# Seven-product FFN down projection: per-pass choice of blocks, a third block in the second half, and evictions deferred into the next group's up projection

A Trainium2 kernel in Tile, reviewed for correctness before it was run.

## The reference

~~~python
import jax, jax.numpy as jnp
from jax import lax
import numpy as np
D_MODEL = 2048
BATCH = 1
SEQ = 256
DEPTH = 2
N_A = DEPTH // 2
N_B = DEPTH - N_A
MIX_W = D_MODEL
MEM_HEADS = 4
MEM_HEAD_DIM = 128
MEM_W = MEM_HEADS * MEM_HEAD_DIM
CHUNK = 128
G_HEADS = 12
G_DIM = 128
G_W = G_HEADS * G_DIM
MLA_HEADS = 12
NOPE_DIM = 128
ROPE_DIM = 64
V_DIM = 128
Q_RANK = 512
KV_RANK = 512
Q_BLOCK = 128
ROPE_THETA = 10000.0
D_FF = 5632
CONV_W = 3
EPS = 1e-6
kernel_name = "yoco_gmlp_mla_memxattn_convffn"
def rmsnorm(x, g):
    x32 = x.astype(jnp.float32)
    y = x32 * lax.rsqrt(jnp.mean(x32 * x32, axis=-1, keepdims=True) + EPS)
    return (y * g.astype(jnp.float32)).astype(x.dtype)
def rope_tables(positions, dtype):
    inv = 1.0 / (ROPE_THETA ** (jnp.arange(0, ROPE_DIM, 2, dtype=jnp.float32) / ROPE_DIM))
    ang = positions.astype(jnp.float32)[..., None] * inv
    return jnp.cos(ang).astype(dtype), jnp.sin(ang).astype(dtype)
def apply_rope(x, cos, sin):
    x1, x2 = jnp.split(x, 2, axis=-1)
    return jnp.concatenate([x1 * cos - x2 * sin, x2 * cos + x1 * sin], axis=-1)
def spatial_gating(z_u, z_v, g_v, w_sp, b_sp):
    B, S, _ = z_u.shape
    u = jax.nn.gelu(z_u, approximate=False)
    v = rmsnorm(jax.nn.gelu(z_v, approximate=False), g_v)
    vb = v.reshape(B, S // CHUNK, CHUNK, G_HEADS, G_DIM)
    w = w_sp * jnp.tril(jnp.ones((CHUNK, CHUNK), w_sp.dtype))
    sv = jnp.einsum('gts,bnsgc->bntgc', w, vb) + b_sp.T[None, None, :, :, None]
    return u * sv.reshape(B, S, G_W)
def mla_attention(q_lat, g_q_lat, w_uq, w_uk, w_uv, c_kv, k_rope, cos, sin):
    B, S, _ = q_lat.shape
    q = (rmsnorm(q_lat, g_q_lat) @ w_uq).reshape(B, S, MLA_HEADS, NOPE_DIM + ROPE_DIM)
    q_nope = q[..., :NOPE_DIM]
    q_rope = apply_rope(q[..., NOPE_DIM:], cos[:, :, None, :], sin[:, :, None, :])
    n_blk = S // Q_BLOCK
    scale = (NOPE_DIM + ROPE_DIM) ** -0.5
    k_pos = jnp.arange(S)
    def to_blocks(t):
        return jnp.moveaxis(t.reshape(B, n_blk, Q_BLOCK, *t.shape[2:]), 1, 0)
    def block(args):
        qn, qr, i = args
        qa = jnp.einsum('bqhn,rhn->bqhr', qn, w_uk)
        s = (jnp.einsum('bqhr,bkr->bhqk', qa, c_kv)
             + jnp.einsum('bqhp,bkp->bhqk', qr, k_rope)).astype(jnp.float32) * scale
        q_pos = i * Q_BLOCK + jnp.arange(Q_BLOCK)
        s = jnp.where(k_pos[None, :] <= q_pos[:, None], s, -jnp.inf)
        p = jax.nn.softmax(s, axis=-1).astype(c_kv.dtype)
        o_lat = jnp.einsum('bhqk,bkr->bqhr', p, c_kv)
        return jnp.einsum('bqhr,rhv->bqhv', o_lat, w_uv)
    o = lax.map(block, (to_blocks(q_nope), to_blocks(q_rope), jnp.arange(n_blk)))
    return jnp.moveaxis(o, 0, 1).reshape(B, S, MLA_HEADS * V_DIM)
def memory_attention(q_m, mem, g_mem, w_mem_kv):
    B, S, _ = q_m.shape
    M = mem.shape[1]
    q = q_m.reshape(B, S, MEM_HEADS, MEM_HEAD_DIM)
    kv = rmsnorm(mem, g_mem) @ w_mem_kv
    k = kv[..., :MEM_W].reshape(B, M, MEM_HEADS, MEM_HEAD_DIM)
    v = kv[..., MEM_W:].reshape(B, M, MEM_HEADS, MEM_HEAD_DIM)
    s = jnp.einsum('bshd,bmhd->bhsm', q, k).astype(jnp.float32) * (MEM_HEAD_DIM ** -0.5)
    p = jax.nn.softmax(s, axis=-1).astype(v.dtype)
    return jnp.einsum('bhsm,bmhd->bshd', p, v).reshape(B, S, MEM_W)
def conv_ffn(h, w_up, cw, cb, w_down):
    S = h.shape[1]
    a = h @ w_up
    ap = jnp.pad(a, ((0, 0), (CONV_W - 1, 0), (0, 0)))
    c = sum(ap[:, k:k + S] * cw[k] for k in range(CONV_W)) + cb
    gate, val = c[..., :D_FF], c[..., D_FF:]
    return (jax.nn.silu(gate) * val) @ w_down
def setup_inputs(seed: int = 0) -> dict:
    key = jax.random.key(seed)
    ks = jax.random.split(key, 26)
    def nrm(k, shape, scale):
        return jax.random.normal(k, shape, jnp.float32) * scale
    def gain(k, shape):
        return 1.0 + 0.05 * jax.random.normal(k, shape, jnp.float32)
    D = D_MODEL
    return {
        "x": nrm(ks[0], (BATCH, SEQ, D), 1.0),
        "mem": nrm(ks[1], (BATCH, 256, D), 1.0),
        "positions": (jnp.arange(SEQ, dtype=jnp.int32)[None, :]
                      + jax.random.randint(ks[2], (BATCH, 1), 0, 1024, dtype=jnp.int32)),
        "g_mix": gain(ks[3], (DEPTH, D)),
        "g_ffn": gain(ks[4], (DEPTH, D)),
        "g_final": gain(ks[5], (D,)),
        "w_in_a": nrm(ks[6], (N_A, D, 2 * G_W + MEM_W), D ** -0.5),
        "g_v": gain(ks[7], (N_A, G_W)),
        "w_sp": nrm(ks[8], (N_A, G_HEADS, CHUNK, CHUNK), CHUNK ** -0.5),
        "b_sp": 1.0 + 0.1 * jax.random.normal(ks[9], (N_A, G_HEADS, CHUNK), jnp.float32),
        "g_kv": gain(ks[10], (D,)),
        "w_kv_a": nrm(ks[11], (D, KV_RANK + ROPE_DIM), D ** -0.5),
        "g_kv_lat": gain(ks[12], (KV_RANK,)),
        "w_in_b": nrm(ks[13], (N_B, D, Q_RANK + MEM_W), D ** -0.5),
        "g_q_lat": gain(ks[14], (N_B, Q_RANK)),
        "w_uq": nrm(ks[15], (N_B, Q_RANK, MLA_HEADS * (NOPE_DIM + ROPE_DIM)), Q_RANK ** -0.5),
        "w_uk": nrm(ks[16], (N_B, KV_RANK, MLA_HEADS, NOPE_DIM), KV_RANK ** -0.5),
        "w_uv": nrm(ks[17], (N_B, KV_RANK, MLA_HEADS, V_DIM), KV_RANK ** -0.5),
        "g_mem": gain(ks[18], (DEPTH, D)),
        "w_mem_kv": nrm(ks[19], (DEPTH, D, 2 * MEM_W), D ** -0.5),
        "w_out": nrm(ks[20], (DEPTH, MIX_W, D), MIX_W ** -0.5),
        "w_ffn_up": nrm(ks[21], (DEPTH, D, 2 * D_FF), D ** -0.5),
        "conv_w": nrm(ks[22], (DEPTH, CONV_W, 2 * D_FF), CONV_W ** -0.5),
        "conv_b": nrm(ks[23], (DEPTH, 2 * D_FF), 0.01),
        "w_ffn_down": nrm(ks[24], (DEPTH, D_FF, D), D_FF ** -0.5),
    }
def reference(x, mem, positions, g_mix, g_ffn, g_final, w_in_a, g_v, w_sp, b_sp,
              g_kv, w_kv_a, g_kv_lat, w_in_b, g_q_lat, w_uq, w_uk, w_uv,
              g_mem, w_mem_kv, w_out, w_ffn_up, conv_w, conv_b, w_ffn_down):
    cos, sin = rope_tables(positions, x.dtype)
    c_kv = None
    k_rope = None
    for l in range(DEPTH):
        if l == N_A:
            kv = rmsnorm(x, g_kv) @ w_kv_a
            c_kv = rmsnorm(kv[..., :KV_RANK], g_kv_lat)
            k_rope = apply_rope(kv[..., KV_RANK:], cos, sin)
        h = rmsnorm(x, g_mix[l])
        if l < N_A:
            z = h @ w_in_a[l]
            main = spatial_gating(z[..., :G_W], z[..., G_W:2 * G_W], g_v[l], w_sp[l], b_sp[l])
            q_m = z[..., 2 * G_W:]
        else:
            j = l - N_A
            z = h @ w_in_b[j]
            main = mla_attention(z[..., :Q_RANK], g_q_lat[j], w_uq[j], w_uk[j], w_uv[j],
                                 c_kv, k_rope, cos, sin)
            q_m = z[..., Q_RANK:]
        mo = memory_attention(q_m, mem, g_mem[l], w_mem_kv[l])
        x = x + jnp.concatenate([main, mo], axis=-1) @ w_out[l]
        x = x + conv_ffn(rmsnorm(x, g_ffn[l]), w_ffn_up[l], conv_w[l], conv_b[l], w_ffn_down[l])
    return rmsnorm(x, g_final)
_drawn_inputs = setup_inputs
def setup_inputs(seed=0):
    import zlib
    import numpy as np
    out = dict(_drawn_inputs(seed))
    spreads = {}
    factors = {'g_v': 3.061,
     'g_kv': 5.241,
     'g_kv_lat': 5.228,
     'g_q_lat': 8.0,
     'g_mem': 8.0,
     'conv_b': 6.249}
    for name, (base, spread) in spreads.items():
        noise = np.random.default_rng([zlib.crc32(name.encode()), seed]).standard_normal(out[name].shape)
        drawn = base * np.exp(spread * noise) if base else spread * noise
        out[name] = __import__('jax').numpy.asarray(drawn.astype(out[name].dtype))
    for name, factor in factors.items():
        out[name] = (out[name] * factor).astype(out[name].dtype)
    return out
~~~

## The kernel before

This version passed the check below.

Parts that the change does not touch are left out, as marked.

~~~python
import math
from contextlib import ExitStack, nullcontext
import concourse.bass as bass
import concourse.tile as tile
from concourse import mybir
from concourse.masks import make_identity
F32 = mybir.dt.float32
F32R = mybir.dt.float32r
I32 = mybir.dt.int32
BF16 = mybir.dt.bfloat16
AF = mybir.ActivationFunctionType
ALU = mybir.AluOpType
AX = mybir.AxisListType
P = 128
D = 2048
S = 256
NB = D // P
GH = 12
GW = GH * 128
MH = 4
MW = 512
FF = 5632
FB = FF // P
QR = 512
KR = 512
ROPE = 64
HALF = ROPE // 2
THETA = 10000.0
EPS = 1e-6
FF_GROUPS = (4, 4, 3)
PLACE = 19
WARM = 7
SEVEN = (3, 5)
BOTH = ((0, 1, 2, 3, 4, 6, 5, 7),) * 2
FIRST = ((0, 1, 2, 3, 4, 5),)
def exact_pieces(value, bits, count):
    pieces, rest = [], value
    for _ in range(count):
        e = math.floor(math.log2(rest)) if rest > 0 else 0
        q = 2.0 ** (e - bits + 1)
        p = math.floor(rest / q) * q
        pieces.append(p)
        rest -= p
        if rest <= 0:
            break
    return pieces
def two_pi_pieces(scale, bits, count):
# ... lines 48 to 51 left out
    out = []
    rest = digits
    for _ in range(count):
        e = 0
        while Fraction(2) ** (e + 1) <= rest:
            e += 1
        while Fraction(2) ** e > rest:
            e -= 1
        q = Fraction(2) ** (e - bits + 1)
        p = (rest // q) * q
        out.append(float(p))
        rest -= p
    return out
class Pending(list):
    def some(self):
        for f in self.pop(0) if self else ():
            f()
    def ask(self, steps, counts):
        for n in counts:
            self.append(steps[:n])
            steps = steps[n:]
        assert not steps
class Turn:
    def __init__(self, nc, p, small, n):
        self.nc, self.p, self.n = nc, p, n
        self.small = small.rearrange("p (b n c) -> p b n c", b=4, c=32)
    def squares(self, first, count):
        src = self.p[:, first * P : (first + count) * P].rearrange("p (n b c) -> p n b c", n=count, b=4)
        self.nc.vector.transpose(self.small[:, :, first : first + count, :].rearrange("p b n c -> p n b c"), src)
    def place(self, q, b):
        lanes = lambda i: slice(32 * i, 32 * i + 32)
        out = self.p[lanes(b)].rearrange("p (n q c) -> p n q c", n=self.n, q=4)[:, :, q, :]
        self.nc.sync.dma_start(out=out, in_=self.small[lanes(q), b])
    def places(self):
        return [lambda q=q, b=b: self.place(q, b) for q in range(4) for b in range(4)]
class Kernel:
    def __init__(self, ctx, tc, t, out):
# ... lines 89 to 92 left out
        pool = lambda name, bufs=1, **k: ctx.enter_context(tc.tile_pool(name=name, bufs=bufs, **k))
# ... lines 94 to 100 left out
    def psum(self, dt=F32):
        return self.ps.tile([P, 512], dt, tag="ps", name=self.uid("ps"))
    def tmp(self, pool, shape, tag, bufs=2, dt=F32):
        return pool.tile(shape, dt, tag=tag, name=self.uid(tag), bufs=bufs)
    def chunk(self, src, nk, ncol, gains=None, twice=False, place=PLACE):
        nc, n = self.nc, nk * ncol
        raw = self.wp.tile([P, 1024], F32, tag="raw", name=self.uid("raw"), bufs=4)
        hi = self.wp.tile([P, 1088], F32R, tag="whi", name=self.uid("whi"), bufs=4)
        lo = self.wp.tile([P, 1088], F32R, tag="wlo", name=self.uid("wlo"), bufs=4)
# ... lines 110 to 129 left out
    def both_halves(self, src, gain):
        nc = self.nc
        raw = self.wp.tile([P, 1024], F32, tag="raw", name=self.uid("raw"), bufs=4)
        hi = self.wp.tile([P, 1088], F32R, tag="whi", name=self.uid("whi"), bufs=4)
        lo = self.wp.tile([P, 1088], F32R, tag="wlo", name=self.uid("wlo"), bufs=4)
# ... lines 135 to 146 left out
    def mm_fm(self, jobs):
# ... lines 148 to 151 left out
        for acc, wh, wl, x, first, last in jobs:
            mm(acc, wl, x[:, :S], start=False, stop=last)
    def gemm_fm(self, src, kbs, nblk, rhs, evict, nk=2, gain=None, hooks={}):
        banks = [self.psum() for _ in range(nblk // 2)]
        accs = [bank[:, i * S : (i + 1) * S] for bank in banks for i in range(2)]
# ... lines 157 to 172 left out
        for b, bank in enumerate(banks):
            evict(2 * b, bank.rearrange("p (b s) -> p b s", b=2))
    def mm_tm(self, acc, x, tb, wh, wl, first, last):
        mm = self.nc.tensor.matmul
        xh, xl = x[:, tb * P : (tb + 1) * P], x[:, S + tb * P : S + (tb + 1) * P]
# ... lines 178 to 180 left out
    def gemm_tm(self, src, nkb, ncol, lhs, evict, nk=2, gain=None, hooks={}, late=0):
# ... lines 182 to 184 left out
        ET = mybir.EngineType
        def half(c, tb, hi, lo):
            for i in range(nk):
                k = c * nk + i
# ... lines 189 to 195 left out
        with order(ET.PE):
            for c in range(nch):
# ... lines 198 to 205 left out
                else:
                    kept.append((c, hi, lo))
                for f in hooks.get(c, ()):
                    f()
            with order(ET.DVE, ET.Activation):
                if late:
                    evict(0, accs[0])
                    for h in range(2):
                        for c, hi, lo in kept:
                            columns(c, hi, lo, h)
                        evict(1 + h, accs[1 + h])
                else:
                    for tb in range(2):
                        evict(tb, accs[tb])
    def raw_load(self, src):
        raw = self.wp.tile([P, 1024], F32, tag="raw", name=self.uid("raw"), bufs=4)
        self.nc.sync.dma_start(out=raw.rearrange("p (k c) -> p k c", k=2), in_=src)
        self.pending.some()
        return raw
    def weight_parts(self, raw):
        nc, n = self.nc, raw.shape[-1]
        hi, lo = (self.wp.tile([P, 1088], F32R, tag=tag, name=self.uid(tag), bufs=4)[:, :n] for tag in ("whi", "wlo"))
        nc.scalar.activation(hi, raw, AF.Copy)
        nc.vector.tensor_tensor(lo, raw, hi.bitcast(F32), ALU.subtract)
        view = lambda x: x.rearrange("p (k c) -> p k c", c=512)
        return view(hi), view(lo)
    def block_sums(self, pool, fp, hv):
        nc = self.nc
        sums = self.tmp(fp, [P, 2, S], "c", 3).rearrange("p a (b s) -> p (a b) s", b=2)
        a11, a21, a12, a22 = hv[:, 0, :P], hv[:, 0, P:], hv[:, 1, :P], hv[:, 1, P:]
        for i, (x, y, op) in enumerate(
            ((a21, a22, ALU.add), (sums[:, 0, :], a11, ALU.subtract), (a11, a21, ALU.subtract), (a12, sums[:, 1, :], ALU.subtract))
        ):
            nc.vector.tensor_tensor(sums[:, i, :], x, y, op)
        s7 = self.tmp(pool, [P, 2, 4, P], "s7", len(SEVEN), F32R)
        nc.scalar.activation(s7[:, 0], sums, AF.Copy)
        nc.vector.tensor_tensor(s7[:, 1], sums, s7[:, 0].bitcast(F32), ALU.subtract)
        return s7
    def three(self, acc, x, w, start=False, stop=False):
        mm = self.nc.tensor.matmul
        (xh, xl), (wh, wl) = x, w
        mm(acc, xh, wh, start=start, stop=False)
        mm(acc, xh, wl, start=False, stop=False)
        mm(acc, xl, wh, start=False, stop=stop)
    def gemm_seven(self, dn, passes, h, s7, total, fresh, pool, raw7):
        nc = self.nc
        sub = lambda o, a, b: nc.vector.tensor_tensor(o, a, b, ALU.subtract)
        add = lambda o, a, b: nc.vector.tensor_tensor(o, a, b, ALU.add)
        ET = mybir.EngineType
        steps = [(half, m) for half, order in enumerate(passes) for m in order]
        src = lambda i, c: self.rows(dn, (2 * steps[i][0] + c) * 512, 512)(2 * steps[i][1], 2)
        seven = lambda i: i < len(steps) and steps[i][1] in s7
        begins, ends = ([passes[half][at] == m for half, m in steps] for at in (0, -1))
        heavy = [[i for i in range(len(steps)) if steps[i][0] == half and seven(i)] for half in range(len(passes))]
        blocks, early, ready, later = {}, {}, {}, []
        out, side = {}, {}
        def load(i):
            half, m = steps[i]
            if not seven(i):
                blocks[i] = [self.raw_load(src(i, c)) for c in range(2)]
                return
            raw = blocks[i] = raw7()
            row = lambda j: self.rows(dn, half * 1024, 1024)(2 * m + j, 1).rearrange("p k (c n) -> p (k c) n", c=2)
            nc.sync.dma_start(out=raw[:, 0:2, :], in_=row(0))
            for c in range(2):
                nc.sync.dma_start(out=raw[:, 3 - c, :], in_=row(1)[:, c, :])
        def differences(i):
            raw = blocks[i]
            early[i] = t13, t24 = [self.tmp(pool, [P, 4, S], "gate", 2).rearrange("p (a b) s -> p a (b s)", a=2) for _ in range(2)]
            sub(t13, raw[:, 1:3, :], raw[:, 0:2, :])
            yield
            sub(t24[:, 0, :], raw[:, 2, :], t13[:, 0, :])
            sub(t24[:, 1, :], raw[:, 3, :], t24[:, 0, :])
            yield
        def prepare(i, beside=iter(())):
            raws = blocks.pop(i)
            if seven(i):
                flat = lambda x: x.rearrange("p a s -> p (a s)")
                raws = [raws[:, 0, :], flat(raws[:, 2:4, :])] + [flat(t) for t in early.pop(i)]
            ready[i] = []
            for w in raws:
                ready[i].append(self.weight_parts(w))
                next(beside, None)
        def block(k, tb):
            return tuple(h[:, k, o + tb * P : o + tb * P + P] for o in (0, S))
        def products(i):
            half, m = steps[i]
            parts = ready.pop(i)
            pick = lambda w, j: (w[0][:, j, :], w[1][:, j, :])
            if begins[i]:
                for key in ((0, 0), (0, 1), (1, 0), (1, 1)):
                    out[key] = self.psum()
            if not seven(i):
                for c in range(2):
                    for tb in range(2):
                        for j in range(2):
                            first, last = begins[i] and j == 0, ends[i] and j == 1
                            self.three(out[tb, c], block(2 * m + j, tb), pick(parts[c], j), first, last)
                return
            first, last = i == heavy[half][0], i == heavy[half][-1]
            if first:
                for key in (1, 5, 6, 7):
                    side[key] = self.psum()
            s = [(s7[m][:, 0, j, :], s7[m][:, 1, j, :]) for j in range(4)]
            b11, b2, t13, t24 = parts
            self.three(side[1], block(2 * m, 0), pick(b11, 0), first, last)
            self.three(out[0, 0], block(2 * m + 1, 0), pick(b2, 1))
            self.three(out[0, 1], s[3], pick(b2, 0))
            self.three(side[5], s[0], pick(t13, 0), first, last)
            self.three(side[7], s[2], pick(t13, 1), first, last)
            self.three(side[6], s[1], pick(t24, 0), first, last)
            self.three(out[1, 0], block(2 * m + 1, 1), pick(t24, 1))
            if last:
                later.extend(combined(half, dict(side)))
        def place(half, tb, c):
            c0 = (2 * half + c) * 512
            return total[:, tb, c0 : c0 + 512]
        def combined(half, p):
            to = {(tb, c): place(half, tb, c) for tb in range(2) for c in range(2)}
            small = lambda tag: self.tmp(pool, [P, 2, S], tag, 2).rearrange("p a s -> p (a s)")
            t = {}
            def first():
                t[1] = to[0, 0] if fresh else small("a")
                nc.scalar.activation(t[1], p[1], AF.Copy)
                t[6] = small("a")
                add(t[6], t[1], p[6])
            def row():
                t[5] = to[0, 1] if fresh else small("hv")
                add(t[5], t[6], p[5])
            def column():
                t[7] = to[1, 0] if fresh else small("hv")
                add(t[7], t[6], p[7])
            def corner():
                t[0] = to[1, 1] if fresh else t[6]
                add(t[0], t[5], p[7])
            todo = [first, row, column, corner]
            if not fresh:
                todo += [lambda k=k, at=at: add(to[at], to[at], t[k]) for k, at in ((1, (0, 0)), (5, (0, 1)), (7, (1, 0)), (0, (1, 1)))]
            return todo
        def collected(half, accs):
            return [lambda at=at, acc=acc: add(place(half, *at), place(half, *at), acc) for at, acc in accs.items()]
        with self.tc.manual_schedule(engines={ET.PE, ET.Activation, ET.DVE, ET.SP}):
            load(0)
            load(1)
            prepare(0)
            for i in range(len(steps)):
                if i + 2 < len(steps):
                    load(i + 2)
                if i + 1 < len(steps):
                    prepare(i + 1, differences(i + 2) if seven(i + 2) else iter(()))
                now, later[:] = later[:4], later[4:]
                products(i)
                for f in now:
                    f()
                if ends[i]:
                    later.extend(collected(steps[i][0], dict(out)))
            for f in later:
                f()
    def scaled(self, out, acc, r):
        self.nc.vector.tensor_tensor(out, acc, r.rearrange("p (o s) -> p o s", o=1).to_broadcast([P, 2, S]), ALU.mult)
    def split(self, hl, x):
        nc = self.nc
        nc.scalar.activation(hl[:, :S], x, AF.Copy)
        nc.vector.tensor_tensor(hl[:, S:], x, hl[:, :S].bitcast(F32), ALU.subtract)
    def split_pair(self, hl, x):
        nc = self.nc
        nc.scalar.activation(hl[:, :, :S], x, AF.Copy)
        nc.vector.tensor_tensor(hl[:, :, S:], x, hl[:, :, :S].bitcast(F32), ALU.subtract)
    def split_gain(self, hl, x, g):
        nc = self.nc
        nc.scalar.activation(hl[:, :S], x, AF.Copy, scale=g)
        nc.vector.scalar_tensor_tensor(hl[:, S:], x, g, hl[:, :S].bitcast(F32), ALU.mult, ALU.subtract)
    def rstd(self, out, sums, n, pool, tag):
        nc = self.nc
        shape = list(out.shape)
        v = self.tmp(pool, shape, tag + "v", 1)
        r = self.tmp(pool, shape, tag + "r", 1)
        q = self.tmp(pool, shape, tag + "q", 1)
        nc.vector.tensor_scalar(v, sums, 1.0 / n, EPS, ALU.mult, ALU.add)
        nc.scalar.activation(r, v, AF.Sqrt)
        nc.vector.reciprocal(r, r)
# ... lines 387 to 394 left out
    def constant_product(self, left, hl):
        acc = self.psum()[:, :S]
        self.nc.tensor.matmul(acc, left, hl[:, :S], start=True, stop=False)
        self.nc.tensor.matmul(acc, left, hl[:, S:], start=False, stop=True)
        return acc
    def square_add(self, ssum, x, first, pool):
        nc = self.nc
        q = self.tmp(pool, [P, 2, S], "sq", 2)
        nc.gpsimd.tensor_tensor(q, x, x, ALU.mult)
        if first:
            nc.gpsimd.tensor_tensor(ssum, q[:, 0, :], q[:, 1, :], ALU.add)
        else:
            for i in range(2):
                nc.gpsimd.tensor_tensor(ssum, ssum, q[:, i, :], ALU.add)
    def constants(self):
        nc, cp = self.nc, self.cp
        self.ones = cp.tile([P, P], F32, name="ones")
        nc.vector.memset(self.ones, 1.0)
        self.ones_r = cp.tile([P, P], F32R, name="ones_r")
        nc.vector.tensor_copy(self.ones_r, self.ones)
        self.kept_gains = cp.tile([P, NG], F32, name="gains")
# ... lines 416 to 419 left out
        self.cT = cp.tile([P, 2, 4, FB * 2], F32, name="cT")
# ... lines 421 to 423 left out
    def masks(self):
        nc, cp = self.nc, self.mb
        self.ident = cp.tile([P, P], F32, name="ident")
        make_identity(nc, self.ident)
        self.keep = cp.tile([P, P], F32, name="keep")
# ... lines 429 to 433 left out
        self.fold = cp.tile([P, P], F32R, name="fold")
        for h in range(2):
            nc.vector.tensor_tensor(self.fold[:, h * ROPE : (h + 1) * ROPE], i2[:, 0, :], i2[:, 1, :], ALU.add)
        self.mask = cp.tile([P, 3 * P], F32, name="mask")
# ... lines 438 to 449 left out
    def rope_tables(self, la):
        nc, t, cp = self.nc, self.t, self.cp
        pi = la.tile([P, S], I32, name="pos_i")
        nc.sync.dma_start(out=pi, in_=t["positions"].rearrange("(o s) -> o s", o=1).to_broadcast([P, S]))
        rows = la.tile([P, 96], F32, name="rope_rows")
# ... lines 455 to 459 left out
        turned = la.tile([P, 96], F32, name="rope_turned")
        nc.vector.transpose(turned, rows)
        inv = la.tile([P, 1], F32, name="inv")
# ... lines 463 to 481 left out
        self.cosT = self.mb.tile([P, S], F32, name="cosT")
        self.sinT = self.mb.tile([P, S], F32, name="sinT")
        nc.vector.tensor_scalar(self.cosT, k, -2.0, 1.0, ALU.mult, ALU.add)
        nc.vector.tensor_scalar(self.sinT, sn, sign, None, ALU.mult)
    def squares(self, total, x, h, pool):
        nc = self.nc
        x = x[:, 4 * h : 4 * h + 4, :]
# ... lines 489 to 493 left out
        nc.vector.tensor_tensor(total, total, sq, ALU.add)
    def both_sums(self, total, pool):
        nc = self.nc
        ssum = self.tmp(pool, [P, S], "ssum0", 2)
# ... lines 498 to 525 left out
    def start(self):
        nc, t, tc = self.nc, self.t, self.tc
        self.x = self.ap.tile([P, NB, S], F32, name="xT")
        self.xhl = self.operand_blocks()
        mhl = self.ap.tile([P, NB, 512], F32R, tag="big", name=self.uid("memhl"))
        self.kT = [self.mk.tile([P, MH, 2 * S], F32R, name="kT0"), self.mb.tile([P, MH, S], F32, name="kT1")]
        self.mv = [pool.tile([P, 2, MW], F32, name=self.uid("mv")) for pool in (self.mk, self.mb)]
        self.rt = self.cp.tile([P, 2], F32, name="rt0")
        self.rb = self.tmp(self.cp, [P, S], "rbc", 2)
        with tc.tile_pool(name="st", bufs=1) as st:
            self.gp = st
            first = st.tile([P, NG + NB * S], F32, name="memT")
            self.gT = first[:, :NG]
            mT = first[:, NG:].rearrange("p (k s) -> p k s", k=NB)
            mrt = st.tile([P, 2], F32, name="mrt")
            mrb = st.tile([P, S], F32, name="mrb")
            mparts = st.tile([P, 4, S], F32, name="mparts")
            xparts = st.tile([P, 4, S], F32, name="xparts")
# ... lines 544 to 554 left out
            kept = {}
            def ask(name, parts):
                kept[name] = self.both_sums(parts, st)
            def columns(name, rt):
# ... lines 559 to 645 left out
    def memory_scores(self, l, h, q, pool, p):
# ... lines 647 to 660 left out
        nc.vector.tensor_reduce(mx, acc.rearrange("p (a m) -> p a m", a=2), AX.X, ALU.max)
        nc.vector.tensor_scalar(mx, mx, -scale, None, ALU.mult)
        a4 = acc.rearrange("p (a m c) -> p a m c", a=2, m=2)
        den = self.tmp(pool, [P, 2], "den", 4)
# ... lines 665 to 667 left out
        for sb in range(2):
            nc.scalar.activation(p[:, sb], p[:, sb], AF.Copy, scale=den[:, sb : sb + 1])
    def memory_out(self, l, h, pT, hl):
        nc, v = self.nc, self.mv[l]
# ... lines 672 to 678 left out
    def operand_blocks(self):
        parts = [self.ap.tile([P, NB // 2, 512], F32R, tag=f"xhl{i}", name=self.uid("xhl")) for i in range(2)]
# ... lines 681 to 684 left out
    def next_operand(self, j, gain):
        x = self.x[:, j : j + 2, :]
        if gain is None:
            self.split_pair(self.xhl(j, 2), x)
        else:
            for i in range(2):
                self.split_gain(self.xhl(j + i, 1)[:, 0, :], x[:, i, :], gain(j + i))
        self.square_add(self.ssum, x, j == 0, self.mb)
    def w_out(self, l, hl, order, hooks={}):
        self.new_hl()
        def group(g):
            def evict(b, acc):
                self.add_residual(4 * g + b, acc)
                self.next_operand(4 * g + b, lambda j: self.gain("g_ffn", l * NB + j))
            self.gemm_fm(self.rows(self.t["w_out"][l], g * 512, 512), order, 4, lambda k: hl[:, k, :], evict, hooks=hooks if g == 0 else {})
        for g in range(4):
            group(g)
    def ffn(self, l, sums, total, fresh, raw7, after=None, hooks={}, tokens=None):
        nc, t = self.nc, self.t
        rb = self.tmp(self.cp, [P, S], "rbc", 2)
        xhl, ssum = self.xhl, self.ssum
        first = {3: [lambda: self.rstd_bc(rb, ssum, D)]}
        up, down = t["w_ffn_up"][l], t["w_ffn_down"][l]
        with self.tc.tile_pool(name=self.uid("ff"), bufs=1) as fp:
            g0 = 0
            for part, ng in enumerate(FF_GROUPS):
                last = part == len(FF_GROUPS) - 1
                s7 = {}
                h = self.ap.tile([P, NB, 512], F32R, tag="big", name=self.uid("h"))
                def conv(b, acc):
                    a = self.tmp(fp, [P, 2, S], "a", 2)
                    self.scaled(a, acc, rb)
                    c = self.tmp(fp, [P, 2, S], "c", 3)
                    for i in range(2):
                        w = lambda j: self.cT[:, l, j, b + i : b + i + 1]
# ... lines 720 to 724 left out
                for g in range(g0, g0 + ng):
                    gate = self.tmp(fp, [P, 4, S], "gate", 2)
                    def eg(b, acc):
                        c = conv(4 * g + b, acc)
                        nc.scalar.activation(gate[:, b : b + 2, :], c, AF.Silu)
                    def ev(b, acc):
                        c = conv(FB + 4 * g + b, acc)
                        hv = self.tmp(fp, [P, 2, S], "hv", 2)
                        nc.vector.tensor_tensor(hv, gate[:, b : b + 2, :], c, ALU.mult)
                        j = 4 * (g - g0) + b
                        self.split_pair(h[:, j : j + 2, :], hv)
                        if j // 2 in (SEVEN if not last else () if l == 0 else SEVEN[:1]):
                            s7[j // 2] = self.block_sums(sums, fp, hv)
                    ks = list(range(NB))
                    pinned = self.tc.manual_schedule(engines={mybir.EngineType.SP}) if fresh and last else nullcontext()
                    extra = [hooks.get((g, i), {}) for i in range(2)]
                    with pinned:
                        self.gemm_fm(self.rows(up, g * 512, 512), ks, 4, lambda k: xhl(k, 1)[:, 0, :], eg, hooks=first if g == 0 else extra[0])
                        self.gemm_fm(self.rows(up, FF + g * 512, 512), ks, 4, lambda k: xhl(k, 1)[:, 0, :], ev, hooks=extra[1])
                if last and l == 0:
                    self.new_hl()
                dn = down[g0 * 512 : (g0 + ng) * 512]
                if not last:
                    self.gemm_seven(dn, BOTH, h, s7, total, fresh and part == 0, fp, raw7)
                    g0 += ng
                    continue
                if tokens is not None:
                    self.gemm_seven(dn, FIRST, h, s7, total, False, fp, raw7)
                    for j in range(2):
                        for tb in range(2):
                            tokens(j, tb, None, last)
                for j in range(0 if tokens is None else 2, 4):
                    src = self.rows(dn, j * 512, 512)
                    if tokens is not None:
                        self.gemm_tm(
                            src, 4 * ng, 512, lambda k: h[:, k, :], lambda tb, acc: tokens(j, tb, acc, last), late=3 if last and j == 3 else 0
                        )
                        continue
                    def ed(b, acc):
                        self.add_residual(4 * j + b, acc)
                        if last:
                            after(4 * j + b)
                    self.gemm_fm(src, list(range(4 * ng)), 4, lambda k: h[:, k, :], ed)
                g0 += ng
    def layer_a(self):
        nc, t, tc = self.nc, self.t, self.tc
# ... lines 771 to 773 left out
        with ExitStack() as ctx:
            la = ctx.enter_context(tc.tile_pool(name="la", bufs=1))
            vn = la.tile([P, 2, GW], F32, name="vn")
            vs = la.tile([P, 2, 3], F32, name="vs")
            zhooks = ({2: [lambda: self.rope_tables(la)]}, {}, {})
            for c in range(3):
                def evz(tb, acc):
                    cols = slice(c * 512, (c + 1) * 512)
                    nc.scalar.activation(vn[:, tb, cols], acc, AF.Gelu, scale=rt[:, tb : tb + 1])
                    nc.scalar.activation(acc, vn[:, tb, cols], AF.Square, accum_out=vs[:, tb, c : c + 1])
                self.gemm_tm(self.rows(w, GW + c * 512, 512), NB, 512, x, evz, hooks=zhooks[c])
            vt = la.tile([P, 2], F32, name="vt")
            vr = la.tile([P, 2], F32, name="vr")
            nc.vector.tensor_reduce(vt, vs, AX.X, ALU.add)
            self.rstd(vr, vt, GW, self.cp, "rt")
            for tb in range(2):
                nc.vector.tensor_scalar(vn[:, tb, :], vn[:, tb, :], vr[:, tb : tb + 1], None, ALU.mult)
            qm = la.tile([P, MH, 2 * S], F32R, name="qm")
            wT, bb = (self.tmp(la, [P, MH * 512], tag, 1)[:, :GW].rearrange("p (g t) -> p g t", g=GH) for tag in ("turned", "square"))
            def spatial_weights():
                nc.sync.dma_start(out=bb, in_=t["b_sp"][0].rearrange("(o g) t -> o g t", o=1).to_broadcast([P, GH, P]))
                nc.sync.dma_start(out=wT, in_=t["w_sp"])
                for g in range(0, GH, 4):
                    mask = self.keep.rearrange("p (o t) -> p o t", o=1).to_broadcast([P, 4, P])
                    nc.vector.tensor_tensor(wT[:, g : g + 4, :], wT[:, g : g + 4, :], mask, ALU.mult)
            def gates(g0):
                for g in range(g0, g0 + 3):
                    acc = self.psum()
                    cols = slice(g * P, (g + 1) * P)
# ... lines 803 to 814 left out
            hl = self.ap.tile([P, NB, 512], F32R, tag="big", name=self.uid("mainhl"))
# ... lines 816 to 839 left out
    def layer_b(self):
# ... lines 841 to 849 left out
        with tc.tile_pool(name="lb", bufs=1) as lb:
            ctx = ExitStack()
            qhl = lb.tile([P, 4, 512], F32R, name="qhl")
            chl = lb.tile([P, 4, 512], F32R, name="chl")
            krs = lb.tile([P, 2, S], F32R, name="krs")
            qm = lb.tile([P, MH, S], F32, name="qm1")
            lt = ctx.enter_context(tc.tile_pool(name="lt", bufs=1))
            def latent(name):
                lat = lt.tile([P, 4, S], F32, name=name)
                sums = lt.tile([P, S], F32, name=name + "s")
# ... lines 860 to 881 left out
            kr = lt.tile([P, S], F32, name="kr")
            krhl = lt.tile([P, 2 * S], F32R, name="krhl")
# ... lines 884 to 899 left out
            hl = self.ap.tile([P, NB, 512], F32R, tag="big", name=self.uid("mainhl"))
            scratch = self.ap.tile([P, NB * 256], F32, tag="xhl0", name="scratch")
            v = scratch[:, :GW]
            values_hl = self.ap.tile([P, NB * 256], F32R, tag="xhl1", name="values_hl")
# ... lines 904 to 916 left out
            lp = ctx.enter_context(tc.tile_pool(name="lp", bufs=1))
            wuq = t["w_uq"][0]
            wuk = t["w_uk"][0].rearrange("r h n -> r (h n)")
            HD = 128 + ROPE
# ... lines 921 to 946 left out
            def scores(h):
# ... lines 948 to 972 left out
                pa[h] = p
            def turn(h):
                p = pa.pop(h)
                acc = self.psum()
# ... lines 977 to 992 left out
            memory = Turn(nc, pm, lp.tile([P, MH * 512], F32, name="small"), 4 * MH)
# ... lines 994 to 999 left out
            with tc.manual_schedule(engines={mybir.EngineType.SP}):
                for i in range(GH // 2):
                    queries(i)
                    keys(i)
                    if i >= 2:
                        run(each(turn, 2 * i - 4, 2 * i - 3))
                    if i in (2, 4):
                        values(i // 2)
                    if i >= 1:
                        run(each(scores, 2 * i - 2, 2 * i - 1))
                    if i >= 2:
                        run(each(attend, 2 * i - 4, 2 * i - 3))
                    if i < MH:
                        mscores(i)
                    if i in (2, 4):
                        memory.squares(4 * i - 8, 8)
                run(each(scores, 10, 11) + each(turn, 8, 9))
                self.pending.ask(memory.places(), [2, 2, 3, 3, 3, 3])
                hooks = {0: each(attend, 8, 9) + each(turn, 10, 11), 2: each(attend, 10, 11), 4: each(mout, *range(MH))}
                self.w_out(1, hl, list(range(NB)), hooks)
            ctx.close()
    def first_ffn(self):
        nc, tc = self.nc, self.tc
        with tc.tile_pool(name="sums", bufs=1) as sp:
            total = sp.tile([P, 2, D], F32, name="total")
            small = {}
            turned = total.rearrange("p a d -> p (a d)").rearrange("p (j s) -> p j s", j=NB)
            def turn(a, i):
                if a == 0:
                    small[a, i] = self.tmp(sp, [P, 1024], "s7", len(SEVEN))
                elif i == 0:
                    both = self.tmp(sp, [P, 2, 1024], "raw7", 1)
                    small[1, 0], small[1, 1] = both[:, 0, :], both[:, 1, :]
                src = total[:, a, 1024 * i : 1024 * (i + 1)]
                tc.keep_in_program_order(nc.vector.transpose(small[a, i], src))
            def place(a, i, q, b):
                lanes = lambda k: slice(32 * k, 32 * k + 32)
                c0 = a * P + 32 * b
                src = small[a, i][lanes(b)].rearrange("p (j q c) -> p j q c", q=4, c=32)[:, :, q, :]
                nc.sync.dma_start(out=turned[lanes(q), 8 * i : 8 * i + 8, c0 : c0 + 32], in_=src)
            def ask():
                order = [(a, i, q, b) for i in range(2) for a in range(2) for q in range(4) for b in range(4)]
                self.pending.ask([call(place, *at) for at in order], [2] * 32)
            def add(j):
                x = self.x[:, j : j + 4, :]
                tc.keep_in_program_order(nc.vector.tensor_tensor(x, x, turned[:, j : j + 4, :], ALU.add))
            call = lambda f, *a: lambda: f(*a)
            hooks = {
                (8, 0): {**{2 * i: [call(turn, i // 2, i % 2)] for i in range(4)}, 7: [ask]},
                (10, 0): {2 * i: [call(add, 4 * i)] for i in (0, 1)},
                (10, 1): {2 * i: [call(add, 4 * i)] for i in (2, 3)},
            }
            self.ffn(0, sp, total, True, lambda: self.tmp(sp, [P, 4, 512], "raw7", 1), after=lambda j: self.next_operand(j, None), hooks=hooks)
    def run(self):
        nc, tc, t = self.nc, self.tc, self.t
        self.constants()
        with tc.tile_pool(name="mb", bufs=1) as self.mb:
            with tc.tile_pool(name="mk", bufs=1) as self.mk:
                ET = mybir.EngineType
# ... lines 1059 to 1063 left out
        with tc.tile_pool(name="fin", bufs=1) as fin, tc.tile_pool(name="sums", bufs=1) as sums_pool:
            xt = fin.tile([P, 2, D], F32, name="xt")
            sums = fin.tile([P, 2, 5], F32, name="fsums")
            r = fin.tile([P, 2], F32, name="froot")
            half = fin.tile([P, 1], F32, name="fexp")
            nc.gpsimd.memset(half, -0.5)
            slot = lambda: self.tmp(fin, [P, NB * S], "slot", 1)
            small = slot().rearrange("p (b a j c) -> p b a j c", b=4, a=2, j=NB)
            gb = []
            def gains():
                gb.append(slot())
                nc.sync.dma_start(out=gb[0][:, :D], in_=t["g_final"].rearrange("(o d) -> o d", o=1).to_broadcast([P, D]))
            def turn(j, a):
                src = self.x[:, j : j + 8, a * P : (a + 1) * P].rearrange("p j (b c) -> p j b c", b=4)
                dst = small[:, :, a, j : j + 8, :].rearrange("p b j c -> p j b c")
                tc.keep_in_program_order(nc.vector.transpose(dst, src))
            def place(q, b):
                lanes = lambda i: slice(32 * i, 32 * i + 32)
                out = xt[lanes(b)].rearrange("p a d -> p (a d)").rearrange("p (j q c) -> p j q c", j=2 * NB, q=4)[:, :, q, :]
                tc.keep_in_program_order(nc.sync.dma_start(out=out, in_=small[lanes(q), b].rearrange("p a j c -> p (a j) c")))
            one = lambda x, tb: x[:, tb : tb + 1]
            def add(tb, c, acc, n, last, scaled=True):
                o = xt[:, tb, c]
                if acc is not None:
                    nc.vector.tensor_tensor(o, acc, o, ALU.add)
                if not last:
                    return
                junk = self.tmp(fin, [P, 512], "fjunk", 2)[:, : c.stop - c.start]
                nc.vector.tensor_tensor_reduce(
                    junk, o, o, 1.0 / D, EPS if n == 0 else sums[:, tb, n - 1 : n], ALU.mult, ALU.add, sums[:, tb, n : n + 1]
                )
                if scaled:
                    nc.vector.tensor_tensor(o, o, gb[0][:, c], ALU.mult)
            def root(tb, n):
                nc.gpsimd.tensor_tensor(one(r, tb), sums[:, tb, n : n + 1], half, ALU.pow)
            def both(tb, c):
                y = xt[:, tb, c]
# ... lines 1101 to 1107 left out
            def store(engine, tb, c):
                engine.dma_start(out=self.out[0, tb * P : (tb + 1) * P, c], in_=xt[:, tb, c])
            def tokens(j, part, acc, last):
                c0 = j * 512
                if not (last and j == 3):
# ... lines 1113 to 1141 left out
INV_FREQ = [float(1.0 / (THETA ** (2.0 * i / ROPE))) for i in range(HALF)]
GAINS = (("g_mem", 32), ("g_mix", 32), ("g_ffn", 32), ("g_kv", 16), ("g_v", 12), ("g_kv_lat", 4), ("g_q_lat", 4))
NG = -(-sum(n for _, n in GAINS) // 16) * 16
_INS = ["g_final", "w_in_a", "b_sp", "w_kv_a", "w_in_b", "w_uq", "w_uk", "w_uv", "w_mem_kv", "w_out", "w_ffn_up", "w_ffn_down"]
# ... lines 1146 to 1166 left out
def kernel(**inputs):
# ... lines 1168 to 1171 left out
    for name, a in laid_out(inputs).items():
        arrays[f"in_{name}"] = a
        t[name] = nc.dram_tensor(f"in_{name}", a.shape, mybir.dt.from_np(a.dtype), kind="ExternalInput").ap()
    out = nc.dram_tensor("out_y", (1, S, D), F32, kind="ExternalOutput").ap()
# ... lines 1176 to 1180 left out
~~~

## The change

The down projection of the FFN uses a seven-product block scheme on some pairs of k-blocks. Each pass now carries its own list of such pairs, so the second half can use three (1, 3, 5) and can end on one. Combining the side banks and evicting the output banks is interleaved with the next step's weight preparation. What is left after the last step is returned as a list and run from hooks in the next group's gate projection, so TensorE need not wait for it. The transposes and adds of the first layer's hooks move later to make room.

~~~diff
--- before.py
+++ after.py
@@ -29,11 +29,11 @@
 EPS = 1e-6
 FF_GROUPS = (4, 4, 3)
 PLACE = 19
 WARM = 7
-SEVEN = (3, 5)
-BOTH = ((0, 1, 2, 3, 4, 6, 5, 7),) * 2
-FIRST = ((0, 1, 2, 3, 4, 5),)
+SEVEN = (3, 5, 1)
+BOTH = ((0, 1, 2, 3, 4, 6, 5, 7), (3, 5)), ((0, 1, 2, 4, 3, 6, 7, 5), (1, 3, 5))
+FIRST = (((0, 1, 2, 3, 4, 5), (3,)),)
 def exact_pieces(value, bits, count):
     pieces, rest = [], value
     for _ in range(count):
         e = math.floor(math.log2(rest)) if rest > 0 else 0
@@ -251,14 +251,14 @@
         nc = self.nc
         sub = lambda o, a, b: nc.vector.tensor_tensor(o, a, b, ALU.subtract)
         add = lambda o, a, b: nc.vector.tensor_tensor(o, a, b, ALU.add)
         ET = mybir.EngineType
-        steps = [(half, m) for half, order in enumerate(passes) for m in order]
+        steps = [(half, m) for half, (order, _) in enumerate(passes) for m in order]
         src = lambda i, c: self.rows(dn, (2 * steps[i][0] + c) * 512, 512)(2 * steps[i][1], 2)
-        seven = lambda i: i < len(steps) and steps[i][1] in s7
-        begins, ends = ([passes[half][at] == m for half, m in steps] for at in (0, -1))
+        seven = lambda i: i < len(steps) and steps[i][1] in passes[steps[i][0]][1]
+        begins, ends = ([passes[half][0][at] == m for half, m in steps] for at in (0, -1))
         heavy = [[i for i in range(len(steps)) if steps[i][0] == half and seven(i)] for half in range(len(passes))]
-        blocks, early, ready, later = {}, {}, {}, []
+        blocks, early, ready = {}, {}, {}
         out, side = {}, {}
         def load(i):
             half, m = steps[i]
             if not seven(i):
@@ -271,22 +271,22 @@
                 nc.sync.dma_start(out=raw[:, 3 - c, :], in_=row(1)[:, c, :])
         def differences(i):
             raw = blocks[i]
             early[i] = t13, t24 = [self.tmp(pool, [P, 4, S], "gate", 2).rearrange("p (a b) s -> p a (b s)", a=2) for _ in range(2)]
-            sub(t13, raw[:, 1:3, :], raw[:, 0:2, :])
-            yield
-            sub(t24[:, 0, :], raw[:, 2, :], t13[:, 0, :])
-            sub(t24[:, 1, :], raw[:, 3, :], t24[:, 0, :])
-            yield
-        def prepare(i, beside=iter(())):
+            def second():
+                sub(t24[:, 0, :], raw[:, 2, :], t13[:, 0, :])
+                sub(t24[:, 1, :], raw[:, 3, :], t24[:, 0, :])
+            return [lambda: sub(t13, raw[:, 1:3, :], raw[:, 0:2, :]), second]
+        def prepare(i, beside):
             raws = blocks.pop(i)
             if seven(i):
                 flat = lambda x: x.rearrange("p a s -> p (a s)")
                 raws = [raws[:, 0, :], flat(raws[:, 2:4, :])] + [flat(t) for t in early.pop(i)]
             ready[i] = []
             for w in raws:
                 ready[i].append(self.weight_parts(w))
-                next(beside, None)
+                if beside:
+                    beside.pop(0)()
         def block(k, tb):
             return tuple(h[:, k, o + tb * P : o + tb * P + P] for o in (0, S))
         def products(i):
             half, m = steps[i]
@@ -297,10 +297,11 @@
                     out[key] = self.psum()
             if not seven(i):
                 for c in range(2):
                     for tb in range(2):
+                        corner = tb == c == 1 and seven(i + 1) and ends[i + 1]
                         for j in range(2):
-                            first, last = begins[i] and j == 0, ends[i] and j == 1
+                            first, last = begins[i] and j == 0, (ends[i] or corner) and j == 1
                             self.three(out[tb, c], block(2 * m + j, tb), pick(parts[c], j), first, last)
                 return
             first, last = i == heavy[half][0], i == heavy[half][-1]
             if first:
@@ -308,60 +309,79 @@
                     side[key] = self.psum()
             s = [(s7[m][:, 0, j, :], s7[m][:, 1, j, :]) for j in range(4)]
             b11, b2, t13, t24 = parts
             self.three(side[1], block(2 * m, 0), pick(b11, 0), first, last)
-            self.three(out[0, 0], block(2 * m + 1, 0), pick(b2, 1))
-            self.three(out[0, 1], s[3], pick(b2, 0))
+            self.three(out[0, 0], block(2 * m + 1, 0), pick(b2, 1), False, ends[i])
+            self.three(out[0, 1], s[3], pick(b2, 0), False, ends[i])
             self.three(side[5], s[0], pick(t13, 0), first, last)
             self.three(side[7], s[2], pick(t13, 1), first, last)
+            self.three(out[1, 0], block(2 * m + 1, 1), pick(t24, 1), False, ends[i])
             self.three(side[6], s[1], pick(t24, 0), first, last)
-            self.three(out[1, 0], block(2 * m + 1, 1), pick(t24, 1))
-            if last:
-                later.extend(combined(half, dict(side)))
         def place(half, tb, c):
             c0 = (2 * half + c) * 512
             return total[:, tb, c0 : c0 + 512]
         def combined(half, p):
             to = {(tb, c): place(half, tb, c) for tb in range(2) for c in range(2)}
+            direct = fresh and not ends[heavy[half][-1]]
             small = lambda tag: self.tmp(pool, [P, 2, S], tag, 2).rearrange("p a s -> p (a s)")
             t = {}
             def first():
-                t[1] = to[0, 0] if fresh else small("a")
+                t[1] = to[0, 0] if direct else small("a")
                 nc.scalar.activation(t[1], p[1], AF.Copy)
                 t[6] = small("a")
                 add(t[6], t[1], p[6])
             def row():
-                t[5] = to[0, 1] if fresh else small("hv")
+                t[5] = to[0, 1] if direct else small("hv")
                 add(t[5], t[6], p[5])
             def column():
-                t[7] = to[1, 0] if fresh else small("hv")
+                t[7] = to[1, 0] if direct else small("hv")
                 add(t[7], t[6], p[7])
             def corner():
-                t[0] = to[1, 1] if fresh else t[6]
+                t[0] = to[1, 1] if direct else t[6]
                 add(t[0], t[5], p[7])
-            todo = [first, row, column, corner]
-            if not fresh:
-                todo += [lambda k=k, at=at: add(to[at], to[at], t[k]) for k, at in ((1, (0, 0)), (5, (0, 1)), (7, (1, 0)), (0, (1, 1)))]
-            return todo
+            adds = [lambda k=k, at=at: add(to[at], to[at], t[k]) for k, at in ((1, (0, 0)), (5, (0, 1)), (7, (1, 0)), (0, (1, 1)))]
+            return [first, row, column, corner], [] if direct else adds
         def collected(half, accs):
-            return [lambda at=at, acc=acc: add(place(half, *at), place(half, *at), acc) for at, acc in accs.items()]
+            order = ((0, 0), (0, 1), (1, 0), (1, 1))
+            def one(at):
+                o = place(half, *at)
+                if fresh and ends[heavy[half][-1]]:
+                    nc.scalar.activation(o, accs[at], AF.Copy)
+                else:
+                    add(o, o, accs[at])
+            return [lambda at=at: one(at) for at in order]
+        run = lambda fs: [f() for f in fs]
+        now, outs, sums, rest = [], [], [], []
         with self.tc.manual_schedule(engines={ET.PE, ET.Activation, ET.DVE, ET.SP}):
             load(0)
             load(1)
-            prepare(0)
+            prepare(0, [])
             for i in range(len(steps)):
+                half = steps[i][0]
                 if i + 2 < len(steps):
                     load(i + 2)
                 if i + 1 < len(steps):
-                    prepare(i + 1, differences(i + 2) if seven(i + 2) else iter(()))
-                now, later[:] = later[:4], later[4:]
+                    beside = differences(i + 2) if seven(i + 2) else []
+                    if outs:
+                        beside, outs = outs, []
+                    elif now:
+                        beside, now = [lambda fs=now: run(fs)] + beside, []
+                    prepare(i + 1, beside)
+                    run(beside)
+                    if half and i >= heavy[half][1]:
+                        run(sums[:2])
+                        sums = sums[2:]
                 products(i)
-                for f in now:
-                    f()
+                if i == heavy[half][-1]:
+                    now, adds = combined(half, dict(side))
+                    run(sums)
+                    sums = adds
                 if ends[i]:
-                    later.extend(collected(steps[i][0], dict(out)))
-            for f in later:
-                f()
+                    outs = collected(half, dict(out))
+            if seven(i):
+                run([outs.pop(3), outs.pop(0)])
+            rest = outs + now + sums
+        return rest
     def scaled(self, out, acc, r):
         self.nc.vector.tensor_tensor(out, acc, r.rearrange("p (o s) -> p o s", o=1).to_broadcast([P, 2, S]), ALU.mult)
     def split(self, hl, x):
         nc = self.nc
@@ -705,9 +725,9 @@
         xhl, ssum = self.xhl, self.ssum
         first = {3: [lambda: self.rstd_bc(rb, ssum, D)]}
         up, down = t["w_ffn_up"][l], t["w_ffn_down"][l]
         with self.tc.tile_pool(name=self.uid("ff"), bufs=1) as fp:
-            g0 = 0
+            g0, rest = 0, []
             for part, ng in enumerate(FF_GROUPS):
                 last = part == len(FF_GROUPS) - 1
                 s7 = {}
                 h = self.ap.tile([P, NB, 512], F32R, tag="big", name=self.uid("h"))
@@ -732,25 +752,29 @@
                         hv = self.tmp(fp, [P, 2, S], "hv", 2)
                         nc.vector.tensor_tensor(hv, gate[:, b : b + 2, :], c, ALU.mult)
                         j = 4 * (g - g0) + b
                         self.split_pair(h[:, j : j + 2, :], hv)
-                        if j // 2 in (SEVEN if not last else () if l == 0 else SEVEN[:1]):
+                        if j // 2 in (SEVEN if not last else () if l == 0 else FIRST[0][1]):
                             s7[j // 2] = self.block_sums(sums, fp, hv)
                     ks = list(range(NB))
                     pinned = self.tc.manual_schedule(engines={mybir.EngineType.SP}) if fresh and last else nullcontext()
-                    extra = [hooks.get((g, i), {}) for i in range(2)]
+                    extra = [dict(hooks.get((g, i), {})) for i in range(2)]
+                    for c in range(len(rest) // 2):
+                        extra[0][c] = rest[2 * c : 2 * c + 2] + extra[0].get(c, [])
+                    rest = []
                     with pinned:
                         self.gemm_fm(self.rows(up, g * 512, 512), ks, 4, lambda k: xhl(k, 1)[:, 0, :], eg, hooks=first if g == 0 else extra[0])
                         self.gemm_fm(self.rows(up, FF + g * 512, 512), ks, 4, lambda k: xhl(k, 1)[:, 0, :], ev, hooks=extra[1])
                 if last and l == 0:
                     self.new_hl()
                 dn = down[g0 * 512 : (g0 + ng) * 512]
                 if not last:
-                    self.gemm_seven(dn, BOTH, h, s7, total, fresh and part == 0, fp, raw7)
+                    rest = self.gemm_seven(dn, BOTH, h, s7, total, fresh and part == 0, fp, raw7)
                     g0 += ng
                     continue
                 if tokens is not None:
-                    self.gemm_seven(dn, FIRST, h, s7, total, False, fp, raw7)
+                    for f in self.gemm_seven(dn, FIRST, h, s7, total, False, fp, raw7):
+                        f()
                     for j in range(2):
                         for tb in range(2):
                             tokens(j, tb, None, last)
                 for j in range(0 if tokens is None else 2, 4):
@@ -1044,11 +1068,12 @@
                 x = self.x[:, j : j + 4, :]
                 tc.keep_in_program_order(nc.vector.tensor_tensor(x, x, turned[:, j : j + 4, :], ALU.add))
             call = lambda f, *a: lambda: f(*a)
             hooks = {
-                (8, 0): {**{2 * i: [call(turn, i // 2, i % 2)] for i in range(4)}, 7: [ask]},
+                (8, 0): {0: [call(turn, 0, 0)], 4: [call(turn, 1, 0)]},
+                (8, 1): {0: [call(turn, 0, 1)], 1: [call(turn, 1, 1)], 2: [ask]},
                 (10, 0): {2 * i: [call(add, 4 * i)] for i in (0, 1)},
-                (10, 1): {2 * i: [call(add, 4 * i)] for i in (2, 3)},
+                (10, 1): {6 + i: [call(add, 8 + 4 * i)] for i in (0, 1)},
             }
             self.ffn(0, sp, total, True, lambda: self.tmp(sp, [P, 4, 512], "raw7", 1), after=lambda j: self.next_operand(j, None), hooks=hooks)
     def run(self):
         nc, tc, t = self.nc, self.tc, self.t
~~~

## The check

The check is the build for the chip, then a run in the instruction-level simulator with its race detector on. The run must end, and the outputs must be finite and agree with the reference within bounds. The ways it can end:

A. it passes
B. a data race: two accesses to the same memory (SBUF, PSUM or DRAM) that nothing orders, a PSUM bank conflict among them
C. a semaphore race: a wait that different increments can meet, or an increment or clear that is not ordered with a wait and can change what the wait sees
D. deadlock or hang: instructions wait on each other for ever, whether the build finds the cycle, the simulator stops, or the run times out
E. NaN or inf turns up in an output or on the way
F. wrong values: finite, but they differ from the reference by more than the check allows
G. a read of memory that was never written or still holds another tile's data, or an access out of bounds
H. the build refuses the kernel: no space, an operand or instruction that the hardware rules do not allow, or a check of the builder such as low-precision accumulation
I. the chip stops the program with an error

## The review, before the run

**Step table.** `BOTH` gives 16 steps. Heavy steps are 3 and 6 in half 0, and 9, 12 and 15 in half 1. `ends` is true at 7 and 15. `SEVEN = (3, 5, 1)` makes `block_sums` fill s7 for 1, 3 and 5, so every heavy step finds its sums. `FIRST` has heavy step 3 only, and `FIRST[0][1]` makes that one sum. `half and i >= heavy[half][1]` never indexes its one-entry list, because half is 0 there.

**Dropped work in `beside`.** `beside, outs = outs, []` would discard the closures from `differences(i + 2)`. `outs` is non-empty only at i=8, and step 10 (m=2) is not heavy, so nothing is lost. At i=7 the list is [now, t13, second]. `prepare(8)` pops two and `run(beside)` runs the third, so `early[9]` is written before `prepare(9)`. The differences for 3, 6, 12 and 15 run beside steps 2, 5, 11 and 14, which each have two raws.

**PSUM banks.** From step 3, out and side hold all eight.
- `combined(0)` runs at i=7 and frees the four side banks. `products(8)` takes four banks.
- The four `outs` run inside `prepare(9)`, before `products(9)` asks for its side banks.
- The third `weight_parts` of `prepare(9)` waits for `products(8)`. That step needs only the side banks freed at i=7, so there is no cycle. The old order also relied on those banks.
- After step 15, `outs.pop(3)` and `outs.pop(0)` free two banks, which the next `gemm_fm` needs. Hook 0 frees two more; hooks 1 and 2 free the sides.

**Start and stop flags.** Step 8 starts all four outputs. Heavy steps never write `out[1, 1]`, so `corner` stops it at step 14. The other three stop at 15 through `ends[i]`. Side banks start at 9 and stop at 15. Each accumulator has its own bank, so no start clears another group's bits (the Trainium skill, "PSUM — Partial Sum Buffer").

**Values in `total`.** In fresh half 0, `direct` is true: `combined` writes at i=7 and `collected` adds at i=8. In fresh half 1, `direct` is false: `collected` copies all four quarters (two at once, two in hook 0), and the adds come in hooks 3 and 4. When not fresh, everything adds. The half 0 adds run at i=12 and 13. The tail has 10 closures, so five hooks take them all.

**SBUF slots.** raw7 has one slot. Loads at i=1, 4, 7, 10, 13 each follow the previous reader at 2, 5, 8, 11. Tags "a" and "hv" hold two tiles each for a half and are released before the next half's `combined`. The next `conv` comes after the hooks.

**Transposes.** `turn(0,0)` and `turn(1,0)` read half 0, already complete. `turn(0,1)` and `turn(1,1)` sit in (8,1), after the tail. All four precede `ask`. Assuming one pop per chunk, 4+16 entries are gone before group 10, and the first adds need 16. By hook 6 of (10,1) about 36 pops were possible against 32 needed.

**Closures.** `half`, `accs` and `t` are parameters or locals of each call, and `fs=now` binds before the reset. The `fp` pool is still open when the tail runs.

**Engines and numerics.** Each new DVE add reads at most one PSUM operand. One more block pair uses seven products in half the columns, a small rounding cost.

**Least trusted: SBUF space.** `len(SEVEN)` going from 2 to 3 costs 4 KiB per partition in both FFNs. The visible tiles in the first are ap 80, wp 50, sums 36, ff 22, mb 17 and cp about 6.3, or 211 KiB. The second, if raw7 is separate, is about 214 KiB. Hidden tiles add a few more. The old version's visible tiles plus a 1 KiB `ssum` already passed 208 KiB, so the default 16 KiB scratch is evidently not all reserved. The limit is then nearer the 224 KiB of the Trainium skill's "SBUF — State Buffer", and the extra tile probably fits. Left-out lines keep this from being closed.

Chances: A 0.72, B 0.02, C 0.01, D 0.06, E 0.01, F 0.04, G 0.03, H 0.10, I 0.01.
Forecast: A

## The result

The version passed the check. It also gave the right result on a Trainium2 chip.

## An earlier try

An earlier version of this change gave wrong values:

~~~text
output 0 (1, 256, 2048): relative error 2.017e-01 (under 2e-2 is asked for); farthest at (0, 19, 1131): 1.514171838760376 for -0.8769349455833435
~~~

From that version to this one:

~~~diff
--- before.py
+++ after.py
@@ -1055,30 +1055,30 @@
                     both = self.tmp(sp, [P, 2, 1024], "raw7", 1)
                     small[1, 0], small[1, 1] = both[:, 0, :], both[:, 1, :]
                 src = total[:, a, 1024 * i : 1024 * (i + 1)]
                 tc.keep_in_program_order(nc.vector.transpose(small[a, i], src))
             def place(a, i, q, b):
                 lanes = lambda k: slice(32 * k, 32 * k + 32)
                 c0 = a * P + 32 * b
                 src = small[a, i][lanes(b)].rearrange("p (j q c) -> p j q c", q=4, c=32)[:, :, q, :]
                 nc.sync.dma_start(out=turned[lanes(q), 8 * i : 8 * i + 8, c0 : c0 + 32], in_=src)
-            def ask(i):
-                order = [(a, i, q, b) for a in range(2) for q in range(4) for b in range(4)]
-                self.pending.ask([call(place, *at) for at in order], [2] * 16)
+            def ask():
+                order = [(a, i, q, b) for i in range(2) for a in range(2) for q in range(4) for b in range(4)]
+                self.pending.ask([call(place, *at) for at in order], [2] * 32)
             def add(j):
                 x = self.x[:, j : j + 4, :]
                 tc.keep_in_program_order(nc.vector.tensor_tensor(x, x, turned[:, j : j + 4, :], ALU.add))
             call = lambda f, *a: lambda: f(*a)
             hooks = {
-                (8, 0): {0: [call(turn, 0, 0)], 4: [call(turn, 1, 0)], 7: [call(ask, 0)]},
-                (8, 1): {0: [call(turn, 0, 1)], 2: [call(turn, 1, 1)], 4: [call(ask, 1)]},
+                (8, 0): {0: [call(turn, 0, 0)], 4: [call(turn, 1, 0)]},
+                (8, 1): {0: [call(turn, 0, 1)], 1: [call(turn, 1, 1)], 2: [ask]},
                 (10, 0): {2 * i: [call(add, 4 * i)] for i in (0, 1)},
-                (10, 1): {2 * i: [call(add, 4 * i)] for i in (2, 3)},
+                (10, 1): {6 + i: [call(add, 8 + 4 * i)] for i in (0, 1)},
             }
             self.ffn(0, sp, total, True, lambda: self.tmp(sp, [P, 4, 512], "raw7", 1), after=lambda j: self.next_operand(j, None), hooks=hooks)
     def run(self):
         nc, tc, t = self.nc, self.tc, self.t
         self.constants()
         with tc.tile_pool(name="mb", bufs=1) as self.mb:
             with tc.tile_pool(name="mk", bufs=1) as self.mk:
                 ET = mybir.EngineType
                 with tc.manual_schedule(engines={ET.PE, ET.Activation, ET.DVE, ET.SP}):
~~~

## Why

The earlier try points to the riskiest place, the reuse of `total` as the destination of its own transposes. `turned = total.rearrange("p a d -> p (a d)").rearrange("p (j s) -> p j s", j=NB)` is the same memory. `turned[lanes(q), 8 * i : 8 * i + 8, ...]` with i=0 covers flat columns 0 to 2047. That is all of `total[:, 0, :]`, both halves of the columns and not just the first 1024. So every placement with i=0 may be issued only after both `turn(0, 0)` and `turn(0, 1)` have read their sources.

The earlier try had `7: [call(ask, 0)]` in (8, 0) and `turn(0, 1)` only in hook 0 of (8, 1). Any placement that the queue released in between wrote over part of `total[:, 0, 1024:2048]` before it was transposed, which is the likely cause of the wrong values. Dependencies follow program order, so nothing raced: the transpose read ordered, finite, wrong data.

The reported element fits. Token 19 lies in lanes 0 to 31, and 1131 is 4 × 256 + 107. That word is written by `place(0, 0, 0, 3)`, the fourth placement of the queue. Two pops before `turn(0, 1)` would reach it; the exact number is in lines not printed, and the next layer spreads errors, so the location is support and not proof.

In the passing version the two late transposes are hooks 0 and 1 of (8, 1), and the single `ask` is hook 2, so all four reads precede all writes. The two late transposes also follow the deferred tail: 10 closures, two per hook, end in hook 4 of (8, 0).

The adds need their placements issued first. `order` has i outermost, so the first 16 of 32 entries fill `turned[:, 0:8]` and the rest fill `turned[:, 8:16]`. At one pop per chunk, 20 entries are gone before group 10, and about 36 pops are possible by hook 6 of (10, 1). The earlier try's adds at hooks 4 and 6 also look late enough by this count. Three things changed together, so no run isolates the cause.

PSUM holds because every bank is evicted before it is needed. Step 15 leaves four output and four side banks full. `run([outs.pop(3), outs.pop(0)])` frees two for the next `gemm_fm`, which asks for `nblk // 2` = 2, and hook 0 frees two more. Leaving out that early eviction would put the evictions in hooks behind matmuls that need the banks; this was not run. In `gemm_seven` each accumulator has a bank of its own, so one group's start cannot clear another's bits.

Accumulation flags close at the right step. No heavy step writes `out[1, 1]`, so `corner` stops it at step 14; the other three stop through `ends[i]`.

In the fresh second half, `collected` copies into `total` and `combined` adds afterwards. The list `rest = outs + now + sums` keeps that order. The order `now + sums + outs` would have two of the adds read quarters of `total` that their copies had not yet written, and the copies would then overwrite the results; this was not run.

`beside, outs = outs, []` discards a waiting `differences` list, but `outs` is set at that point only at i=8, and step 10 is not heavy.

`len(SEVEN)` becoming 3 fits in SBUF, as the build shows. How much room is left is not settled. The pops inside `chunk` and the body of `gemm_fm` are not printed.

## On a chip

The version also gave the right result on a Trainium2 chip, so the simulator's answer was borne out there. "PSUM — Partial Sum Buffer" says that the PSUM `has_written` bits that a previous kernel left behind persist between kernels; here every accumulation in `gemm_seven` begins with a start flag, which is the code's protection; the start of those in `gemm_fm` is in lines not printed. Nothing shown says how often the chip run was repeated.

## The review in hindsight

The forecast of a pass was right, and most of its work stands: the step table, the bank handover after step 15, the flags and the order of copies and adds.

The step that most likely separates this version from the failing one is "All four precede `ask`." It is correct, but the review gave no reason for checking it. It never said that `turned` is `total`, nor that `8 * i : 8 * i + 8` with i=0 spans both column halves of `total[:, 0, :]`. With that stated, the move of the transposes into (8, 1) would have been the place to name as least trusted. The same count shows why a queue split per i cannot start before `turn(0, 1)`.

The review instead trusted SBUF space least. It estimated from the visible tiles, saw that the old version already exceeded 208 KiB, and left the question open as it had to; the build closed it.

The pop count of 4+16 before group 10 was honestly marked as an assumption. It remains one, since the lines that pop are not printed.

## What to carry to other kernels

When a buffer is rearranged in place through a view of itself, write out which flat range each write covers and check that every read of the old data in that range comes earlier in program order. Splitting a queue of such writes into parts is safe only if each part's destination no longer holds unread sources. A scheduler that keeps the program order of conflicting accesses will then run a wrong order faithfully, and it can show up as finite wrong values rather than as a race.
